# A change to a kernel

A Trainium2 kernel in raw Bass. Each change is traced through the code before it is run; then its result is given, and at the end why.

## The inputs

From the reference program:

~~~python
D_MODEL = 1024
BATCH = 1
SEQ = 128
DEPTH = 2
DEC_BATCH = 1
DEC_SEQ = 256
PAST_LEN = 128
GRID_W = 64
CHUNK = 128
Q_BLOCK = 128
SGU_GROUPS = 4
SGU_WIDTH = 256
MLA_HEADS = 4
MLA_Q_LORA = 256
MLA_KV_LORA = 128
MLA_NOPE = 64
MLA_ROPE = 32
MLA_V = 64
NA_HEADS = 4
NA_HEAD_DIM = 64
NA_WIN_ROWS = 8
NA_WIN_COLS = 16
DIFF_HEADS = 4
DIFF_QK_DIM = 64
DIFF_V_DIM = 2 * DIFF_QK_DIM
N_BRANCHES = 4
PEER_HEADS = 8
PEER_N_KEYS = 128
PEER_N_EXPERTS = PEER_N_KEYS * PEER_N_KEYS
PEER_KEY_DIM = 256
PEER_TOPK = 16
PEER_TOKEN_BLOCK = 128
ROPE_THETA = 10000.0
LN_EPS = 1e-6
NEG_BIG = -1e30
DEEPNORM_ALPHA = (2 * DEPTH) ** 0.25
DEEPNORM_BETA = (8 * DEPTH) ** -0.25
SPLITS = (SGU_WIDTH, SGU_WIDTH,
          MLA_Q_LORA, MLA_KV_LORA, MLA_ROPE,
          NA_HEADS * NA_HEAD_DIM, NA_HEADS * NA_HEAD_DIM, NA_HEADS * NA_HEAD_DIM,
          DIFF_HEADS * 2 * DIFF_QK_DIM, DIFF_HEADS * 2 * DIFF_QK_DIM, DIFF_HEADS * DIFF_V_DIM)
IN_WIDTH = sum(SPLITS)
~~~

The reference program's inputs, by name, type and shape:

~~~text
x_prompt: float32 [1, 128, 1024]
x_sample: float32 [1, 256, 1024]
cache_mla_ckv: float32 [1, 2, 128, 128]
cache_mla_krope: float32 [1, 2, 128, 32]
cache_na_k: float32 [1, 2, 128, 4, 64]
cache_na_v: float32 [1, 2, 128, 4, 64]
cache_diff_k: float32 [1, 2, 128, 4, 128]
cache_diff_v: float32 [1, 2, 128, 4, 128]
c: float32 [1, 1024]
c_ctx: float32 [1024]
w_mod: float32 [2, 1024, 6144]
b_mod: float32 [2, 6144]
w_in: float32 [2, 1024, 3232]
sgu_norm_g: float32 [2, 256]
sgu_w: float32 [2, 4, 128, 128]
sgu_b: float32 [2, 4, 128]
mla_q_norm_g: float32 [2, 256]
mla_w_uq: float32 [2, 256, 384]
mla_kv_norm_g: float32 [2, 128]
mla_w_ukv: float32 [2, 128, 512]
na_rpb: float32 [2, 4, 15, 31]
diff_lambda_q1: float32 [2, 64]
diff_lambda_k1: float32 [2, 64]
diff_lambda_q2: float32 [2, 64]
diff_lambda_k2: float32 [2, 64]
diff_norm_g: float32 [2, 128]
w_branch_a: float32 [2, 256, 1024]
w_branch_b: float32 [2, 256, 1024]
w_branch_c: float32 [2, 256, 1024]
w_branch_d: float32 [2, 512, 1024]
w_gate: float32 [2, 1024, 4096]
b_gate: float32 [2, 4096]
w_out: float32 [2, 1024, 1024]
ln1_g: float32 [2, 1024]
ln1_b: float32 [2, 1024]
peer_w_q: float32 [2, 1024, 2048]
peer_subkeys: float32 [2, 8, 2, 128, 128]
peer_u: float32 [2, 16384, 1024]
peer_v: float32 [2, 16384, 1024]
ln2_g: float32 [2, 1024]
ln2_b: float32 [2, 1024]
~~~

## The kernel

This version passes the check below. Parts that the changes do not touch are left out, as marked.

~~~python
from contextlib import ExitStack
import math
import numpy as np
import concourse.bass as bass
from concourse import mybir
F32 = mybir.dt.float32
I32 = mybir.dt.int32
U32 = mybir.dt.uint32
ALU = mybir.AluOpType
ACT = mybir.ActivationFunctionType
AX = mybir.AxisListType
P = 128
D = 1024
KD = D // P
DEPTH = 2
NT = 3
GRID_W = 64
EPS = 1e-6
ALPHA = (2 * DEPTH) ** 0.25
HEADS = 4
NOPE, ROPE, MV = 64, 32, 64
MQK = NOPE + ROPE
NA_D = 64
DQK, DV = 64, 128
PH, TOPK, NKEYS = 8, 16, 128
NEXP = NKEYS * NKEYS
KSEL = PH * TOPK
NEG_BIG = -1e30
LOWEST = -3.0e38
IN_W = 3232
AU, AV, CQ, CKV, KR, NQ, NK, NV, DQ, DK, DVO = 0, 256, 512, 768, 896, 928, 1184, 1440, 1696, 2208, 2720
C_CKV, C_KR, C_NK, C_NV, C_DK, C_DV, C_W = 0, 128, 160, 416, 672, 1184, 1696
OUT_A, OUT_B, OUT_C, OUT_D = 0, 256, 512, 768
# ... lines 34 to 36 left out
W_SLOT = 1024
W_RING = 6
TT_FIRST = [0, 3, 7, 11]
B_NQ, B_NK, B_DQ, B_DK, TT_BLOCKS = 3, 5, 7, 11, 15
TT_SRC = [[CQ, CQ + 128, CKV], [NQ, NQ + 128, NK, NK + 128],
          [DQ + 128 * i for i in range(4)], [DK + 128 * i for i in range(4)]]
TT_CACHE = {0: [(2, C_CKV)], 1: [(2, C_NK), (3, C_NK + 128)], 3: [(i, C_DK + 128 * i) for i in range(4)]}
BRANCH_K = [2, 2, 2, 4]
HEAD_LAG = 2
P_BUFS = 6
SMALL_UQ, SMALL_KV = 0, 1
S_UKV, S_SW = 0, 512
STAGES = [(0, (0,)), (0, (1, 2)), (1, (0,)), (1, (1, 2))]
LATENT, CONTEXT = (1, 3), (0, 2)
EXPERT_TILES = [(0, 0), (0, 1), (0, 2), (1, 0), (1, 1), (1, 2)]
TILE_NO = {lt: n for n, lt in enumerate(EXPERT_TILES)}
TILES = len(EXPERT_TILES)
ALL_EXPERTS = KSEL * TILES
SMALL = 8
TIGHT, TOGETHER = (0, 3), (4, 5)
PAIR = 2
STEP_EXPERTS = [tuple(range(e, e + PAIR)) for e in range(0, ALL_EXPERTS, PAIR)]
ALL_STEPS = len(STEP_EXPERTS)
STEP_OF = {e: g for g, es in enumerate(STEP_EXPERTS) for e in es}
FIRST_STEP = [STEP_OF[KSEL * n] for n in range(TILES)] + [ALL_STEPS]
def done_at(apart, packed):
    out = []
    for g, es in enumerate(STEP_EXPERTS):
        n = es[0] // KSEL
        at = g + (packed if n in TOGETHER else apart)
        out.append(max(at, out[-1] + (g == FIRST_STEP[n])) if out else at)
    return out
GELU_AT, WTS_AT, DIAG_AT, SUM_AT = done_at(1, 1), done_at(2, 1), done_at(3, 2), done_at(4, 2)
PLACES = SUM_AT[-1] + 1
def steps_at(when):
    out = [[] for _ in range(PLACES)]
    for p, g in enumerate(when):
        out[g].append(p)
    return out
GELU_IN, WTS_IN, DIAG_IN, SUM_IN = steps_at(GELU_AT), steps_at(WTS_AT), steps_at(DIAG_AT), steps_at(SUM_AT)
V_LAG = 6
U_SMALL, V_SMALL, U_MORE, V_MORE = 4, 7, 5, 5
RINGS = U_SMALL + V_SMALL
MORE = 5
PACKED = RINGS // 2 + MORE
CELLS = RINGS + 2 * MORE
MORE_AT = 13184
def row_slots():
    slot, use, before, uses, last = {}, {}, {}, {}, {}
    for n in range(TILES):
        for k in range(KSEL):
            e = KSEL * n + k
            if n not in TOGETHER:
                more = n not in TIGHT
                cu, cv = k % (U_SMALL + U_MORE * more), k % (V_SMALL + V_MORE * more)
                cu = cu if cu < U_SMALL else RINGS + cu - U_SMALL
                cv = U_SMALL + cv if cv < V_SMALL else RINGS + U_MORE + cv - V_SMALL
                takes = [("u", e, cu, (cu,)), ("v", e, cv, (cv,))]
            else:
                c = 2 * ((k + RINGS // 2) % PACKED)
                takes = [("uv", e, CELLS + c // 2, (c, c + 1) if c < RINGS - 1 else (c + 1, c + 2))]
# ... lines 98 to 105 left out
ROW_SLOT, ROW_USE, ROW_BEFORE = row_slots()
def rows_of_dot(e):
    return ("uv" if e // KSEL in TOGETHER else "u", e)
def rows_of_sum(e):
    return ("uv" if e // KSEL in TOGETHER else "v", e)
M_BANKS = 6
HEAD_GROUPS = 4
HG = PH // HEAD_GROUPS
TOPK_PIECES = 15
BEST_PIECE = 11
def spread(ap, axis, n):
    shape = list(ap.shape)
    shape[axis] = n
    return ap.broadcast_to(shape)
def heads_of(m):
    return [(i, kind, h) for kind in "BCD" for i in range(len(STAGES[m][1])) for h in range(HEADS)]
def head_step(m, w):
    heads = heads_of(m)
    scores = [("s", m, w, n) for n in range(2 if heads[w][1] == "D" else 1)] if w < len(heads) else []
    pt = [("pt", m, w - HEAD_LAG)] if 0 <= w - HEAD_LAG < len(heads) else []
    o = [("o", m, w - HEAD_LAG - 1)] if w > HEAD_LAG else []
    return scores, pt + o
def branch_items(m, b):
    ot = [("ot", m, b, k) for k in range(BRANCH_K[b])]
    out = []
    for half in range(2):
        gates = [("gate", m, b, 4 * half + n) for n in range(4)]
        products = [("br", m, b, 4 * half + n) for n in range(4)]
        if half == 0:
            out += {0: ot, 3: gates + ot}.get(b, ot + gates) + products
        else:
            out += gates + products
    if b == 3:
        out[len(out) // 2:len(out) // 2] = [("ln1_rows", m)] + [("gb", m, q) for q in range(2)]
    return out
def gates_first(m):
    return [("gate", m, 0, n) for n in range(4)]
def middle_order(m):
    heads = heads_of(m)
    per = len(heads) // 3
    for w in range(len(heads) + HEAD_LAG + 1):
        p = min(w // per, 2)
        i = w - p * per
        scores, rest = head_step(m, w)
        if i == 0:
# ... lines 151 to 154 left out
            for n, x in enumerate(late):
                share[wait + n * (steps - wait) // len(late)].append(x)
        yield from scores
        yield from share[i]
        yield from rest
def mod_stage(l):
    return CONTEXT[l]
def modt(l, j):
    return ("modt", mod_stage(l), j, l)
def mod_by_vector(l, j):
    return l == 0 and j >= 4
def mod_items(l, parts):
    out, parts = [], list(parts)
    for n, j in enumerate(parts):
        if mod_by_vector(l, j):
            out += [("macc", mod_stage(l), j, k, l) for k in range(2)] + [modt(l, j)]
        else:
            out += [("mod", mod_stage(l), j, l)] + ([modt(l, parts[n - 1])] if n else [])
    return out if mod_by_vector(l, parts[-1]) else out + [modt(l, parts[-1])]
def stage_items(m):
    l, tiles = STAGES[m]
    T = len(tiles)
# ... lines 177 to 209 left out
    def proj(j):
        return [("proj", 1, j, i) for i in range(len(latent))]
# ... lines 212 to 226 left out
WORK = work()
PLACE = {x: n for n, x in enumerate(WORK)}
def cost(x):
    T = len(STAGES[x[1]][1])
    return {"mod": 7, "modt": 1, "macc": 6, "hT": 1, "proj": 7, "norms": 12 * T, "gate": 1.8 * T, "sgu": 1, "tt": 1,
            "mq": 2, "kv": 1, "mqt": 1, "mkt": 1, "s": 1.5, "pt": 1, "o": 1, "ot": 1, "br": 0.6 * T, "outs": 8, "gb": 1.5,
            "mix": 7, "ln1": 9, "h2T": 2, "h2": 1, "pq": 1.8 * T, "ps": 1, "topk": 12 / HEAD_GROUPS}.get(x[0], 0)
def deal(first, last, steps):
    total = sum(cost(x) for x in WORK[first:last])
    out, done, n = [], 0.0, first
    for i in range(len(steps)):
        while n < last and done < total * (i + 1) / len(steps):
            done += cost(WORK[n])
            n += 1
        out.append(n)
    return out
# ... lines 243 to 255 left out
        first, last = PLACE[("topk", m + 1, 0, 1, 2)], begin[min(m + 3, 4)]
# ... lines 257 to 263 left out
def finish_items(n):
    return [("fsum", n)] + [("fg", n, q) for q in range(2)] + [("fin", n)] + [("fl", n, q) for q in range(4)]
FINISH_AT = {SUM_AT[FIRST_STEP[n + 1] - 1]: n for n in range(TILES)}
def program():
    at, g, out = schedule(), 0, []
    for place in range(len(WORK) + 1):
        while g < len(at) and at[g] <= place:
            out.append(("step", g))
            if g in FINISH_AT:
                out += finish_items(FINISH_AT[g])
            g += 1
        out += WORK[place:place + 1]
    return out
PROGRAM = program()
LATENT_SHARE = {"proj": (1, 1), "mix": (1, 1), "pq": (1, 1), "gate": (1, 1), "br": (1, 1), "ps": (1, 1), "h2": (1, 1),
                "s": (2, 3), "pt": (2, 3), "o": (2, 3), "ot": (2, 3), "tt": (2, 3), "kv": (2, 3), "mqt": (2, 3), "mkt": (2, 3)}
def vector_sums():
    at, out = schedule(), []
    for e in range(ALL_EXPERTS):
        k, place = e % KSEL, at[SUM_AT[STEP_OF[e]]]
        x = WORK[place] if place < len(WORK) else ("end", -1)
        n, of = LATENT_SHARE.get(x[0], (0, 1)) if x[1] in LATENT else (0, 1) if x[0] in ("topk", "norms", "ln1") else (1, 4)
        out.append(SMALL <= k and (k + 1) * n // of > k * n // of)
    return out
VECTOR_SUM = vector_sums()
def by_vector(e):
    return VECTOR_SUM[e]
SUM_NO, _sums = [], {True: 0, False: 0}
for _e in range(ALL_EXPERTS):
    SUM_NO.append(_sums[by_vector(_e)])
    _sums[by_vector(_e)] += 1
def sums_before(e, vector):
    return sum(by_vector(i) == vector for i in range(e))
XN_NO, _made = {}, 0
# ... lines 298 to 305 left out
EXPERT_WORK = ("step", "fsum", "fg", "fin", "fl")
FIXED_BY = {"proj": "a", "gate": "a", "sgu": "v", "mq": "v", "kv": "a", "mqt": "v", "mkt": "a", "pt": "a", "ot": "a",
# ... lines 308 to 322 left out
NO_PSUM = ("begin", "macc", "norms", "outs", "ln1_rows", "ln1", "topk", "step", "fsum", "fin")
ITEMS = [x for x in PROGRAM if x[0] not in NO_PSUM]
INDEX = {x: n for n, x in enumerate(ITEMS)}
EVAC_BY = [evacuator(x) for x in ITEMS]
EVAC_COUNT = []
# ... lines 328 to 331 left out
ROWS = [x[1:] for x in WORK if x[0] == "s"]
ROW_NO = {x: n for n, x in enumerate(ROWS)}
LOCAL = {x: n - ROW_NO[(x[0], 0, 0)] for n, x in enumerate(ROWS)}
D_HEADS = [x for x in ROWS if heads_of(x[0])[x[1]][1] == "D" and x[2] == 0]
C_HEADS = [x for x in ROWS if heads_of(x[0])[x[1]][1] == "C" and x[0] in LATENT]
SLOTS = []
# ... lines 338 to 357 left out
SLOT_OF = {s: n for n, s in enumerate(SLOTS)}
HEAD_SLOTS = W_RING + RINGS * D // W_SLOT
HEAD_LAST = max(n for n, s in enumerate(SLOTS) if s[1] == 0)
# ... lines 361 to 391 left out
PACK = ([("mod", j, q) for j in range(12) for q in range(4)] + [("in", j, q) for j in range(7) for q in range(4)]
# ... lines 393 to 395 left out
PACK_OF = {s: n for n, s in enumerate(PACK)}
def slot_width(s):
    if s[0] == "small" and s[2] == SMALL_UQ:
        return 768
    if s[0] == "in":
        return 2 * min(512, IN_W - 512 * s[2])
    return W_SLOT
class Views:
    def __init__(self, work, words, T, base):
# ... lines 405 to 408 left out
        def take(n):
            at[0] += n
            return at[0] - n
        def region(o, n):
            assert o + n <= words
            return work[:, o:o + n]
# ... lines 415 to 462 left out
        small = cands + 2048
        assert HG * 256 <= 1024 and (base or small + 896 <= MORE_AT)
        self.S = [region(scores + 2048 * i, 2048).rearrange("p (c n) -> p c n", c=16) for i in range(T)]
        self.cand, self.eq = region(cands, 1024), region(cands + 1024, 1024)
# ... lines 467 to 472 left out
M_WORDS = 25952
HEAD_BASE = 10560
def build(nc, a, outs):
    with ExitStack() as ctx:
        def sb(name, words, dt=F32):
            return ctx.enter_context(nc.sbuf_tensor(name, [P, words], dt))
        def sem(name):
            return ctx.enter_context(nc.semaphore(name))
# ... lines 481 to 486 left out
        wring = sb("wring", W_RING * W_SLOT)
        stat = sb("stat", 256)
        pstat = sb("pstat", 32)
        work = sb("work", M_WORDS)
        i16 = sb("i16", 256, U32)[:, :].rearrange("p (c k) -> p c k", c=16)
        bi = sb("bi", 256, U32)[:, :].rearrange("p (r n) -> p r n", r=2)
        gates = sb("gates", NT * KSEL)
        experts = sb("experts", NT * KSEL, I32)
        h2a = sb("h2a", D)
        acc = sb("acc", D)
        wdiag = sb("wdiag", SMALL * P)[:, :].rearrange("p (j n) -> p j n", j=SMALL)
        dots = sb("dots", SMALL)
        acts = sb("acts", SMALL)
        wts = sb("wts", SMALL)
        ring = sb("ring", RINGS * D)
        psum = ctx.enter_context(nc.psum_tensor("psum", [P, 8, 512], F32))
        ident = consts[:, K_ID:K_ID + P]
        ones = consts[:, K_ON:K_ON + 1]
        VIEW = [Views(work, M_WORDS, len(tiles), 0 if m else HEAD_BASE) for m, (_, tiles) in enumerate(STAGES)]
        def pair_of_rows(key):
            c = 2 * (ROW_SLOT[key] - CELLS) * D
            return ring[:, c:c + 2 * D] if c + 2 * D <= RINGS * D else work[:, MORE_AT + c - 2 * (RINGS // 2) * D:MORE_AT + c - 2 * (RINGS // 2) * D + 2 * D]
        def row(what, e):
            if e // KSEL not in TOGETHER:
                c = ROW_SLOT[(what, e)] * D
                return ring[:, c:c + D] if c < RINGS * D else work[:, MORE_AT + c - RINGS * D:MORE_AT + c - RINGS * D + D]
            both = pair_of_rows(("uv", e))
            return both[:, 0:D] if what == "u" else both[:, D:2 * D]
        def weights(n, width):
            p = W_PLACE[n]
            if p < W_RING:
                return wring[:, p * W_SLOT:p * W_SLOT + width]
            return ring[:, (p - W_RING) * W_SLOT:(p - W_RING) * W_SLOT + width]
        def h2_of(t):
            return h2a[:, :] if t == 0 else VIEW[LATENT[0]].h2[:, t - 1, :]
        setup_loaded, silu_done = sem("setup_loaded"), sem("silu_done")
        psum_full, dve_evac, act_evac, probs_ready = sem("psum_full"), sem("dve_evac"), sem("act_evac"), sem("probs_ready")
        w_ready = [sem(f"w_ready{i}") for i in range(HEAD_SLOTS)]
        part_used = sem("part_used")
        rows_in, cache_in, bias_in, ln1_in = (sem(n) for n in ("rows_in", "cache_in", "bias_in", "ln1_in"))
        stored, y_stored = sem("stored"), sem("y_stored")
        dve_step = sem("dve_step")
        macc_ready, xn_ready, norms_ready, new_ready, kb_ready = (
            sem(n) for n in ("macc_ready", "xn_ready", "norms_ready", "new_ready", "kb_ready"))
        cols_ready = sem("cols_ready")
        lam_in, lam_out, sq_in, sq_out, psq_in, psq_out = (sem(n) for n in ("lam_in", "lam_out", "sq_in", "sq_out", "psq_in", "psq_out"))
        negmax_ready, weights_ready = sem("negmax_ready"), sem("weights_ready")
        outs_ready, merge_done, x_ready = sem("outs_ready"), sem("merge_done"), sem("x_ready")
        best_ready, gate_exp, experts_ready = sem("best_ready"), sem("gate_exp"), sem("experts_ready")
        got = [sem(f"got{i}") for i in range(CELLS + PACKED)]
        dots_ready, gelu_ready, wts_ready, diags_made, rows_added, rows_acc = (
            sem(n) for n in ("dots_ready", "gelu_ready", "wts_ready", "diags_made", "rows_added", "rows_acc"))
        sums_ready, sums_free = sem("sums_ready"), sem("sums_free")
        def bank(name):
            return psum[:, INDEX[name] % M_BANKS, :]
        def full(eng, name):
            eng.wait_ge(psum_full, INDEX[name] + 1)
        def evacuated(eng, name):
            n = INDEX[name]
            eng.wait_ge({"v": dve_evac, "a": act_evac, "p": probs_ready}[EVAC_BY[n]], probs_count(name) if EVAC_BY[n] == "p" else EVAC_COUNT[n])
        def probs_count(name):
            return ROW_NO[name[1:]] + 1
        def all_evacuated(eng, names_):
            for who in "va":
                last = [n for n in names_ if EVAC_BY[INDEX[n]] == who]
                if last:
                    evacuated(eng, max(last, key=lambda n: INDEX[n]))
        def key_blocks(m):
            return list(range(VIEW[m].blocks))
        with nc.Block() as block:
            @block.sync
            def _(sp):
# ... lines 559 to 565 left out
                for n, s in enumerate(SLOTS):
# ... lines 567 to 576 left out
                    sp.dma_start(weights(n, width), a["wpack"][l, PACK_OF[key], :, 0:width]).then_inc(w_ready[W_PLACE[n]], 16)
                for n, (l, t) in enumerate(EXPERT_TILES):
                    if l == DEPTH - 1:
                        sp.wait_ge(x_ready, n + 1)
# ... lines 581 to 584 left out
            def _(pe):
                pe.wait_ge(setup_loaded, 16 * 7)
                pe.wait_ge(silu_done, 1)
                def slot(s, k):
                    n = SLOT_OF[s]
                    pe.wait_ge(w_ready[W_PLACE[n]], 16 * W_USE[n])
                    return weights(n, slot_width(s)).rearrange("p (k n) -> p k n", k=k)
                def room(name):
                    if INDEX[name] >= M_BANKS:
                        evacuated(pe, ITEMS[INDEX[name] - M_BANKS])
                    return bank(name)
                def expert_step(g):
                    for e in [e for p in SUM_IN[g] for e in STEP_EXPERTS[p] if not by_vector(e)]:
                        if e % KSEL == 0 and e:
                            pe.wait_ge(sums_free, e // KSEL)
                        pe.wait_ge(got[ROW_SLOT[rows_of_sum(e)]], 16 * ROW_USE[rows_of_sum(e)])
                        pe.wait_ge(diags_made, SUM_NO[e] + 1)
                        for q in range(2):
                            last = nc.tensor.matmul(psum[:, 6 + q, :], wdiag[:, SUM_NO[e] % SMALL, :], row("v", e)[:, 512 * q:512 * (q + 1)],
                                                    start=(e % KSEL == 0), stop=False)
                        last.then_inc(rows_added, 1)
                def expert_work(it):
                    kind, n = it[0:2]
                    if kind == "step":
                        expert_step(n)
                    elif kind == "fsum":
                        pe.wait_ge(rows_acc, sums_before(KSEL * (n + 1), True))
                        for q in range(2):
                            last = nc.tensor.matmul(psum[:, 6 + q, :], ident, acc[:, 512 * q:512 * (q + 1)], start=False, stop=True)
                        last.then_inc(sums_ready, 1)
                    elif kind in ("fg", "fl"):
                        l, t = EXPERT_TILES[n]
                        q = it[2]
                        out = room(it)
                        if kind == "fg":
                            evacuated(pe, modt(l, 11))
                        c = min(t, 1)
                        for k in range(4):
                            col = modT[l][:, 40 + 4 * q + k, c:c + 1] if kind == "fg" else cols[:, l, C_L2 + 4 * q + k:C_L2 + 4 * q + k + 1]
                            last = nc.tensor.matmul(out[:, k * P:(k + 1) * P], spread(col, 1, P), ident, start=True, stop=True)
                        last.then_inc(psum_full, 1)
                for it in PROGRAM:
# ... lines 627 to 632 left out
                    T, N = v.T, v.N
# ... lines 634 to 754 left out
                    elif kind == "kv":
# ... lines 756 to 758 left out
                        nc.tensor.matmul(out, v.TT[:, 2, b * P:(b + 1) * P], small[:, S_UKV:S_UKV + 512],
                                         start=True, stop=True).then_inc(psum_full, 1)
                    elif kind == "mqt":
                        i = it[2]
# ... lines 763 to 775 left out
                    elif kind == "s":
# ... lines 777 to 788 left out
                        else:
                            lo = 64 * n
                            q, k = v.TT[lo:lo + 64, B_DQ + h, i * P:(i + 1) * P], v.TT[lo:lo + 64, B_DK + h, 0:nk]
                        nc.tensor.matmul(out[:, 0:nk], q, k, start=True, stop=True).then_inc(psum_full, 1)
                    elif kind == "pt":
                        w = it[2]
# ... lines 795 to 850 left out
                    elif kind == "ps":
                        i, q = it[2:]
                        out = room(it)
                        sub = slot(("sub", m, q // 2), 8)
                        if (i, q) == (0, 0):
                            all_evacuated(pe, [("pq", m, c) for c in range(16)])
                        for n in range(4):
                            c = 4 * q + n
                            last = nc.tensor.matmul(out[:, n * P:(n + 1) * P], v.qT[:, c, i * P:(i + 1) * P], sub[:, c % 8, :], start=True, stop=True)
                        last.then_inc(psum_full, 1)
            @block.scalar
            def _(act):
                act.wait_ge(setup_loaded, 16 * 7)
                nc.scalar.activation(silu, silu, ACT.Silu).then_inc(silu_done, 1)
                def taken(ins):
                    return ins.then_inc(act_evac, 1)
                sq, psq = [0], [0]
                def square_roots(width, scale):
                    sq[0] += 1
                    act.wait_ge(sq_in, sq[0])
                    nc.scalar.activation(stat[:, 16:16 + width], stat[:, 0:width], ACT.Sqrt,
                                         bias=consts[:, K_EPS:K_EPS + 1], scale=scale).then_inc(sq_out, 1)
                def expert_step(g):
                    for p in GELU_IN[g]:
                        es = STEP_EXPERTS[p]
                        act.wait_ge(dots_ready, es[-1] + 1)
                        s = es[0] % SMALL
                        nc.scalar.activation(acts[:, s:s + len(es)], dots[:, s:s + len(es)], ACT.Gelu).then_inc(gelu_ready, 1)
                    for p in DIAG_IN[g]:
                        act.wait_ge(wts_ready, p + 1)
                        for e in STEP_EXPERTS[p]:
                            if by_vector(e):
                                continue
                            d = SUM_NO[e]
                            if d >= SMALL:
                                act.wait_ge(rows_added, d - SMALL + 1)
                            nc.scalar.activation(wdiag[:, d % SMALL, :], ident, ACT.Identity, scale=wts[:, e % SMALL:e % SMALL + 1])\
                                .then_inc(diags_made, 1)
                def expert_work(it):
                    kind, n = it[0:2]
                    if kind == "step":
                        expert_step(n)
                    elif kind == "fg":
                        q = it[2]
                        if q == 0:
                            act.wait_ge(sums_ready, n + 1)
                        full(act, it)
                        taken(nc.scalar.copy(acc[:, 512 * q:512 * (q + 1)], bank(it)))
                    elif kind == "fin":
                        psq[0] += 1
                        act.wait_ge(psq_in, psq[0])
                        nc.scalar.activation(pstat[:, 1:2], pstat[:, 0:1], ACT.Sqrt, bias=consts[:, K_EPS:K_EPS + 1]).then_inc(psq_out, 1)
                def shift_scale(it, sh, sc):
                    kind, m, i, q = it
                    l, tiles = STAGES[m]
                    c = min(tiles[0], 1)
                    full(act, it)
                    evacuated(act, modt(l, 3 if kind == "hT" else 9))
                    for k in range(4):
                        n = 4 * q + k
                        last = nc.scalar.activation(VIEW[m].hT[:, n, i * P:(i + 1) * P], bank(it)[:, k * P:(k + 1) * P], ACT.Identity,
                                                    bias=modT[l][:, sh + n, c:c + 1], scale=modT[l][:, sc + n, c:c + 1])
                    taken(last)
                for it in PROGRAM:
# ... lines 915 to 920 left out
                    T, N = v.T, v.N
                    if kind == "begin":
                        if m in CONTEXT:
                            if m:
                                full(act, ("ps", m - 1, len(STAGES[m - 1][1]) - 1, 3))
                            act.dma_start(rows[:, :], a["rows"][l:l + 1, 0:R_L1G].broadcast_to([P, R_L1G])).then_inc(rows_in, 16)
                        square_roots(T, 1.0)
# ... lines 928 to 930 left out
                    elif kind == "mod" and EVAC_BY[INDEX[it]] == "a":
# ... lines 932 to 934 left out
                        else:
                            act.wait_ge(experts_ready, HEAD_GROUPS * TILE_NO[(l, 0)])
                            act.wait_ge(cols_ready, DEPTH)
                        taken(nc.scalar.copy(v.modacc[0:2, it[2] % 2, :], bank(it)[0:2, :]))
                    elif kind == "modt" and EVAC_BY[INDEX[it]] == "a":
# ... lines 940 to 942 left out
                        for n in range(4):
                            last = nc.scalar.activation(modT[l_][:, 4 * j + n, :], bank(it)[:, 2 * n:2 * n + 2], ACT.Identity,
                                                        bias=cols[:, l_, C_BM + 4 * j + n:C_BM + 4 * j + n + 1])
                        taken(last)
# ... lines 947 to 951 left out
                    elif kind == "norms":
                        if m in LATENT:
                            act.wait_ge(experts_ready, HEAD_GROUPS * (TILE_NO[(l, 0)] + 1))
                            if l:
                                act.wait_ge(x_ready, 3)
# ... lines 957 to 959 left out
                        if m in CONTEXT:
                            act.wait_ge(lam_in, l + 1)
                            nc.scalar.activation(stat[:, 48:50], stat[:, 46:48], ACT.Exp).then_inc(lam_out, 1)
                            act.wait_ge(new_ready, l + 1)
                            for n, (c, width) in enumerate([(CKV, 128), (KR, 32), (NK, 256), (NV, 256), (DK, 512), (DVO, 512)]):
                                act.dma_start(outs[2 + n][l], v.proj[:, 0, c:c + width]).then_inc(stored, 16)
                    elif kind == "gate":
# ... lines 967 to 973 left out
                        elif i == 0:
                            act.wait_ge(cols_ready, DEPTH)
                            evacuated(act, modt(l, 9))
                        taken(nc.scalar.activation(v.sg[:, n % 4, :], bank(it)[:, 0:N], ACT.Tanh, scale=0.5,
                                                   bias=cols[:, l, C_BG + i:C_BG + i + 1]))
                    elif kind == "tt" and it[3]:
# ... lines 980 to 995 left out
                    elif kind == "s":
# ... lines 997 to 1003 left out
                        if what == "C" and m in LATENT:
                            src, scale = v.nbs[:, C_HEADS.index((m, w, 0)) % 2, 0:nk], 1.0
                        else:
                            src, scale = bank(it)[:, 0:nk], (MQK if what == "B" else 64) ** -0.5
                        nc.scalar.activation(v.PB[r % P_BUFS][:, 0:nk], src, ACT.Exp, bias=stat[:, 64 + r:65 + r], scale=scale,
                                             accum_out=stat[:, 112 + r:113 + r]).then_inc(probs_ready, 1)
                    elif kind == "pt":
                        w = it[2]
# ... lines 1012 to 1042 left out
                    elif kind == "topk" and it[4] == BEST_PIECE:
                        t = tiles[it[2]]
                        act.wait_ge(best_ready, HEAD_GROUPS * TILE_NO[(l, t)] + it[3] + 1)
                        gt = gates[:, t * KSEL + it[3] * HG * TOPK:t * KSEL + (it[3] + 1) * HG * TOPK]
                        nc.scalar.activation(gt, gt, ACT.Exp).then_inc(gate_exp, 1)
            @block.vector
            def _(dve):
                dve.wait_ge(setup_loaded, 16 * 7)
                steps = [0]
                def step(ins):
                    steps[0] += 1
                    ins.then_inc(dve_step, 1)
                def sync():
                    dve.wait_ge(dve_step, steps[0])
                def link(ins):
                    step(ins)
                    sync()
                def taken(ins):
                    return ins.then_inc(dve_evac, 1)
                sq, psq = [0], [0]
                def roots(width):
                    sync()
                    sq[0] += 1
                    dve.sem_inc(sq_in, 1)
                    dve.wait_ge(sq_out, sq[0])
                    link(nc.vector.reciprocal(stat[:, 32:32 + width], stat[:, 16:16 + width]))
                bn = stat[:, 160:256]
                def mean_var(slot_, src, width):
                    nb = (width + 511) // 512
                    part = bn[:, 12 * (slot_ % 3):12 * (slot_ % 3) + 6 * nb]
                    for i in range(nb):
                        step(nc.vector.bn_stats(part[:, 6 * i:6 * i + 6], src[:, i * (width // nb):(i + 1) * (width // nb)]))
                    sync()
                    link(nc.vector.bn_aggr(bn[:, 36 + 2 * slot_:38 + 2 * slot_], part))
                    step(nc.vector.tensor_copy(stat[:, slot_:slot_ + 1], bn[:, 37 + 2 * slot_:38 + 2 * slot_]))
                def expert_step(g):
                    for e in [e for p in SUM_IN[g] for e in STEP_EXPERTS[p] if by_vector(e)]:
                        add_row(e)
                    if g < ALL_STEPS:
                        n = STEP_EXPERTS[g][0] // KSEL
                        l, t = EXPERT_TILES[n]
                        if g == FIRST_STEP[n]:
                            m = [n_ for n_, (l_, ts) in enumerate(STAGES) if l_ == l and t in ts][0]
                            evacuated(dve, ("h2", m, STAGES[m][1].index(t), 0))
                            evacuated(dve, ("h2", m, STAGES[m][1].index(t), 1))
                        for e in STEP_EXPERTS[g]:
                            u, key = row("u", e), rows_of_dot(e)
                            dve.wait_ge(got[ROW_SLOT[key]], 16 * ROW_USE[key])
                            nc.vector.tensor_tensor_reduce(u, u, h2_of(t), 1.0, 0.0, ALU.mult, ALU.add,
                                                           dots[:, e % SMALL:e % SMALL + 1]).then_inc(dots_ready, 1)
                    for p in WTS_IN[g]:
                        e, size = STEP_EXPERTS[p][0], len(STEP_EXPERTS[p])
                        s, tk = e % SMALL, EXPERT_TILES[e // KSEL][1] * KSEL + e % KSEL
                        dve.wait_ge(gelu_ready, p + 1)
                        if e >= SMALL:
                            dve.wait_ge(diags_made, sums_before(e - SMALL + size, False))
                        if e >= SMALL and sums_before(e - SMALL + size, True):
                            dve.wait_ge(rows_acc, sums_before(e - SMALL + size, True))
                        nc.vector.tensor_tensor(wts[:, s:s + size], acts[:, s:s + size], gates[:, tk:tk + size], ALU.mult).then_inc(wts_ready, 1)
                def add_row(e):
                    n, w, v_row = e // KSEL, wts[:, e % SMALL:e % SMALL + 1], row("v", e)
                    dve.wait_ge(wts_ready, STEP_OF[e] + 1)
                    dve.wait_ge(got[ROW_SLOT[rows_of_sum(e)]], 16 * ROW_USE[rows_of_sum(e)])
                    if SUM_NO[e] == sums_before(KSEL * n, True):
                        if n:
                            dve.wait_ge(sums_ready, n)
                        ins = nc.vector.tensor_scalar(acc[:, :], v_row, w, None, ALU.mult)
                    else:
                        dve.wait_ge(rows_acc, SUM_NO[e])
                        ins = nc.vector.scalar_tensor_tensor(out=acc[:, :], in0=v_row, scalar=w, in1=acc[:, :], op0=ALU.mult, op1=ALU.add)
                    ins.then_inc(rows_acc, 1)
                def expert_work(it):
                    kind, n = it[0:2]
                    if kind == "step":
                        expert_step(n)
                        return
                    l, t = EXPERT_TILES[n]
                    xt = x[:, t, :]
                    if kind == "fg":
                        q = it[2]
                        if q == 0:
                            dve.wait_ge(sums_ready, n + 1)
                        evacuated(dve, it)
                        link(nc.vector.tensor_tensor(psum[:, 6 + q, :], psum[:, 6 + q, :], acc[:, 512 * q:512 * (q + 1)], ALU.mult))
                        xs = x[:, t, 512 * q:512 * (q + 1)]
                        link(nc.vector.scalar_tensor_tensor(out=xs, in0=xs, scalar=ALPHA, in1=psum[:, 6 + q, :], op0=ALU.mult, op1=ALU.add))
                        if q:
                            dve.sem_inc(sums_free, 1)
                    elif kind == "fin":
                        for i in range(2):
                            step(nc.vector.bn_stats(pstat[:, 8 + 6 * i:14 + 6 * i], xt[:, 512 * i:512 * (i + 1)]))
                        sync()
                        link(nc.vector.bn_aggr(pstat[:, 20:22], pstat[:, 8:20]))
                        link(nc.vector.tensor_copy(pstat[:, 0:1], pstat[:, 21:22]))
                        psq[0] += 1
                        dve.sem_inc(psq_in, 1)
                        dve.wait_ge(psq_out, psq[0])
                        link(nc.vector.reciprocal(pstat[:, 2:3], pstat[:, 1:2]))
                    elif kind == "fl":
                        q = it[2] % 2
                        xs = xt[:, 512 * q:512 * (q + 1)]
                        full(dve, it)
                        if it[2] < 2:
                            ins = nc.vector.scalar_tensor_tensor(out=xs, in0=xs, scalar=pstat[:, 20:21], in1=bank(it), op0=ALU.subtract, op1=ALU.mult)
                        else:
                            evacuated(dve, ("fl", n, q))
                            ins = nc.vector.scalar_tensor_tensor(out=xs, in0=xs, scalar=pstat[:, 2:3], in1=bank(it), op0=ALU.mult, op1=ALU.add)
                        taken(ins)
                        if it[2] == 3:
                            evacuated(dve, it)
                            dve.sem_inc(x_ready, 1)
                def normalised(m, i, k):
                    nc.vector.tensor_scalar(VIEW[m].xn[:, i, :], x[:, STAGES[m][1][i], :], bn[:, 36 + 2 * k:37 + 2 * k], stat[:, 32 + k:33 + k],
                                            ALU.subtract, ALU.mult).then_inc(xn_ready, 1)
                def shift_scale(it, sh, sc):
                    kind, m, i, q = it
                    l, tiles = STAGES[m]
                    c = min(tiles[0], 1)
                    full(dve, it)
                    evacuated(dve, modt(l, 3 if kind == "hT" else 9))
                    for k in range(4):
                        n = 4 + k
                        last = nc.vector.tensor_scalar(VIEW[m].hT[:, n, i * P:(i + 1) * P], bank(it)[:, k * P:(k + 1) * P],
                                                       modT[l][:, sc + n, c:c + 1], modT[l][:, sh + n, c:c + 1], ALU.mult, ALU.add)
                    taken(last)
# ... lines 1168 to 1188 left out
                def rotate(dst, src, t, groups, half, kc, ks, hold):
                    cs = spread(consts[:, kc + (t - 1) * half:kc + t * half].unsqueeze(1), 1, groups)
                    sn = spread(consts[:, ks + (t - 1) * half:ks + t * half].unsqueeze(1), 1, groups)
                    x1, x2 = src[:, :, 0:half], src[:, :, half:2 * half]
                    bufs = [hold[:, i * groups * half:(i + 1) * groups * half].rearrange("p (g n) -> p g n", g=groups) for i in range(4)]
                    for b_, (u, w) in zip(bufs, [(x1, cs), (x2, sn), (x2, cs), (x1, sn)]):
                        step(nc.vector.tensor_tensor(b_, u, w, ALU.mult))
                    sync()
                    step(nc.vector.tensor_tensor(dst[:, :, 0:half], bufs[0], bufs[1], ALU.subtract))
                    return nc.vector.tensor_tensor(dst[:, :, half:2 * half], bufs[2], bufs[3], ALU.add)
                def norms(m):
                    v, (l, tiles) = VIEW[m], STAGES[m]
                    T = v.T
# ... lines 1202 to 1236 left out
                    if m in CONTEXT:
# ... lines 1238 to 1241 left out
                        sync()
                        link(nc.vector.tensor_reduce(stat[:, 46:48], rows[:, R_LAM:R_LAM + 256].rearrange("p (i n) -> p i n", i=2)[:, :, 0:64],
                                                     AX.X, ALU.add))
                        dve.sem_inc(lam_in, 1)
                        dve.wait_ge(lam_out, l + 1)
                        link(nc.vector.tensor_tensor(stat[:, 50:51], stat[:, 49:50], stat[:, 48:49], ALU.subtract))
                        link(nc.vector.tensor_tensor(stat[:, 51:52], stat[:, 50:51], cols[:, l, C_LI:C_LI + 1], ALU.subtract))
                        link(nc.vector.tensor_scalar(rows[:, R_DG:R_DG + P], rows[:, R_DG:R_DG + P], cols[:, l, C_LI + 1:C_LI + 2], None, ALU.mult))
                def ln1(m, i):
                    v, (l, tiles) = VIEW[m], STAGES[m]
                    xt = x[:, tiles[i], :]
                    if i == 0:
                        dve.wait_ge(ln1_in, 16 * (m + 1))
                    mean_var(0, xt, D)
                    roots(1)
                    link(nc.vector.scalar_tensor_tensor(out=xt, in0=xt, scalar=bn[:, 36:37], in1=v.ln1[:, 0:D], op0=ALU.subtract, op1=ALU.mult))
                    link(nc.vector.scalar_tensor_tensor(out=xt, in0=xt, scalar=stat[:, 32:33], in1=v.ln1[:, D:2 * D], op0=ALU.mult, op1=ALU.add))
                    mean_var(0, xt, D)
                    roots(1)
                    normalised(m, i, 0)
# ... lines 1262 to 1281 left out
                def top_experts(m, i, g):
                    v, (l, tiles) = VIEW[m], STAGES[m]
                    t = tiles[i]
                    h0, n0 = g * HG, g * HG * TOPK
                    nc_, nh = slice(2 * h0, 2 * h0 + 2 * HG), slice(n0, n0 + HG * TOPK)
                    cand, v16, i16f, best = v.cand[:, 0:256 * HG], v.v16, v.i16f, v.best
                    eq, selA, selB = v.eq[:, 0:256 * HG], v.selA[:, nh], v.selB[:, nh]
                    if g == 0:
                        all_evacuated(dve, [("ps", m, i, q) for q in range(4)])
                    yield from top16(2 * HG, lambda c: v.S[i][:, 2 * h0 + c, :], lambda c: v16[:, 2 * h0 + c, :], lambda c: i16[:, 2 * h0 + c, :])
                    yield
                    step(nc.vector.tensor_copy(i16f[:, nc_, :], i16[:, nc_, :]))
                    vv = v16.rearrange("p (h m) k -> p h m k", m=2)
                    for h in range(HG):
                        step(nc.vector.tensor_tensor(cand[:, 256 * h:256 * (h + 1)].rearrange("p (a b) -> p a b", a=16),
                                                     spread(vv[:, h0 + h, 0, :].unsqueeze(2), 2, 16),
                                                     spread(vv[:, h0 + h, 1, :].unsqueeze(1), 1, 16), ALU.add))
                    sync()
                    yield
                    bv = bi[:, 0, :].rearrange("p (h k) -> p h k", h=PH)
                    yield from top16(HG, lambda h: cand[:, 256 * h:256 * (h + 1)], lambda h: best[:, h0 + h, :], lambda h: bv[:, h0 + h, :])
                    yield
                    gt = gates[:, t * KSEL + n0:t * KSEL + n0 + HG * TOPK].rearrange("p (h k) -> p h k", h=HG)
                    bg = best[:, h0:h0 + HG, :]
                    nc.vector.tensor_tensor(gt, bg, spread(bg[:, :, 0:1], 2, TOPK), ALU.subtract).then_inc(best_ready, 1)
                    link(nc.vector.tensor_scalar(bi[:, 1, nh], bi[:, 0, nh], 4, None, ALU.logical_shift_right))
                    link(nc.vector.tensor_copy(selA, bi[:, 1, nh]))
                    link(nc.vector.tensor_scalar(bi[:, 1, nh], bi[:, 0, nh], 15, None, ALU.bitwise_and))
                    link(nc.vector.tensor_copy(selB, bi[:, 1, nh]))
                    yield
                    iota = spread(consts[:, K_IO:K_IO + 16].unsqueeze(1), 1, HG * TOPK)
                    ii = i16f.rearrange("p (h m) k -> p h m k", m=2)
                    for k, sel in ((0, selA), (1, selB)):
                        e3 = eq.rearrange("p (n k) -> p n k", n=HG * TOPK)
                        link(nc.vector.tensor_tensor(e3, spread(sel.unsqueeze(2), 2, 16), iota, ALU.is_equal))
                        for h in range(HG):
                            eh = eq[:, 256 * h:256 * (h + 1)].rearrange("p (n k) -> p n k", n=TOPK)
                            step(nc.vector.tensor_tensor(eh, eh, spread(ii[:, h0 + h, k, :].unsqueeze(1), 1, TOPK), ALU.mult))
                        sync()
                        link(nc.vector.tensor_reduce(sel, e3, AX.X, ALU.add))
                        yield
                    link(nc.vector.scalar_tensor_tensor(out=selA, in0=selA, scalar=float(NKEYS), in1=selB, op0=ALU.mult, op1=ALU.add))
                    link(nc.vector.tensor_scalar(selA, selA, cols[:, l, C_LO:C_LO + 1], None, ALU.add))
                    nc.vector.tensor_copy(experts[:, t * KSEL + n0:t * KSEL + n0 + HG * TOPK], selA).then_inc(experts_ready, 1)
                    dve.wait_ge(gate_exp, HEAD_GROUPS * TILE_NO[(l, t)] + g + 1)
                    link(nc.vector.tensor_reduce(stat[:, 0:HG], gt, AX.X, ALU.add))
                    link(nc.vector.reciprocal(stat[:, 32:32 + HG], stat[:, 0:HG]))
                    link(nc.vector.tensor_tensor(gt, gt, spread(stat[:, 32:32 + HG].unsqueeze(2), 2, TOPK), ALU.mult))
                    yield
                for l in range(DEPTH):
                    for lo in (8, 32):
                        c = cols[:, l, C_BM + lo:C_BM + lo + 8]
                        step(nc.vector.tensor_scalar(c, c, 1.0, None, ALU.add))
                    c = cols[:, l, C_BG:C_BG + 32]
                    nc.vector.tensor_scalar(c, c, 0.5, None, ALU.mult).then_inc(cols_ready, 1)
                sync()
                choosing = {}
                for it in PROGRAM:
                    if it[0] in EXPERT_WORK:
                        expert_work(it)
                        continue
                    kind, m = it[0], it[1]
                    v = VIEW[m]
                    l, tiles = STAGES[m]
                    T, N = v.T, v.N
                    if kind == "begin":
                        if l:
                            dve.wait_ge(x_ready, max(TILE_NO[(l - 1, t)] for t in tiles) + 1)
                        for i in range(T):
# ... lines 1351 to 1359 left out
                    elif kind == "modt" and EVAC_BY[INDEX[it]] == "v":
                        j, l_ = it[2:]
                        full(dve, it)
                        taken(nc.vector.tensor_tensor(modT[l_][:, 4 * j:4 * j + 4, :], bank(it)[:, 0:8].rearrange("p (n c) -> p n c", c=2),
                                                      spread(cols[:, l_, C_BM + 4 * j:C_BM + 4 * j + 4].unsqueeze(2), 2, 2), ALU.add))
                    elif kind in ("hT", "h2T"):
                        if it[3] == 1:
# ... lines 1367 to 1387 left out
                    elif kind == "mq":
                        i = it[2]
                        if i == 0:
                            if m in LATENT:
                                dve.wait_ge(cache_in, 16 * (l + 1))
                            for b in range(v.blocks):
                                src = spread((v.cache[:, C_KR:C_KR + 32] if b == T else v.proj[:, b, KR:KR + 32]).unsqueeze(1), 1, HEADS)
                                step(nc.vector.tensor_copy(v.KB[:, b, :, NOPE:MQK], src))
                            sync()
# ... lines 1397 to 1416 left out
                    elif kind == "s":
# ... lines 1418 to 1423 left out
                        if what == "C" and m in LATENT:
# ... lines 1425 to 1431 left out
                            evacuated(dve, it)
                            nc.vector.tensor_reduce(nm, v.nbs[:, c % 2, :], AX.X, ALU.max, negate=True).then_inc(negmax_ready, 1)
                        else:
                            link(nc.vector.tensor_reduce(nm, bank(it)[:, 0:nk], AX.X, ALU.max, negate=True))
# ... lines 1436 to 1517 left out
            def _(pool):
                pool.wait_ge(setup_loaded, 16 * 7)
                def ask(what, e):
                    key = (what, e)
                    for was, b in ROW_BEFORE[key]:
                        if was == "u":
                            pool.wait_ge(dots_ready, b + 1)
                        else:
                            pool.wait_ge(rows_acc if by_vector(b) else rows_added, SUM_NO[b] + 1)
                    at = EXPERT_TILES[e // KSEL][1] * KSEL + e % KSEL
                    index = bass.IndirectOffsetOnAxis(ap=experts[:, at:at + 1], axis=0)
# ... lines 1529 to 1534 left out
                for n in range(TILES):
# ... lines 1536 to 1539 left out
                    for k in range(KSEL):
                        e = KSEL * n + k
                        if k % (HG * TOPK) == 0:
                            pool.wait_ge(experts_ready, e // (HG * TOPK) + 1)
                        if n in TOGETHER:
                            ask("uv", e)
# ... lines 1546 to 1550 left out
_OUTS = [(1, 128, 1024), (1, 256, 1024), (2, 128, 128), (2, 128, 32), (2, 128, 256), (2, 128, 256), (2, 128, 512), (2, 128, 512)]
_SHAPES = [(1, 128, 1024), (1, 256, 1024), (1, 2, 128, 128), (1, 2, 128, 32), (1, 2, 128, 4, 64), (1, 2, 128, 4, 64),
           (1, 2, 128, 4, 128), (1, 2, 128, 4, 128)]
def shape_constants():
# ... lines 1555 to 1560 left out
    c[:, K_MA:K_MA + 256] = np.tile(np.where(inside, 0.0, NEG_BIG), (2, 4))
# ... lines 1562 to 1567 left out
        row, cc = (tok // GRID_W).astype(np.float32), (tok % GRID_W).astype(np.float32)
# ... lines 1569 to 1575 left out
    def put(key, block):
        pack[:, PACK_OF[key], :, 0:block.shape[-1]] = block
    def rows_of(w, col, width, k0, nk):
        block = w[:, k0 * P:(k0 + nk) * P, col:col + width].reshape(DEPTH, nk, P, width)
        return block.transpose(0, 2, 1, 3).reshape(DEPTH, P, nk * width)
# ... lines 1581 to 1625 left out
def kernel(**inputs):
    import concourse.bacc as _bacc
    from concourse.bass_utils import run_bass_kernel_spmd as _run
    nc = _bacc.Bacc("TRN2", target_bir_lowering=False, num_devices=1)
    arrays = {f"in_{n}": w for n, w in layouts({k: np.asarray(w) for k, w in inputs.items()}).items()}
    a = {n[3:]: nc.dram_tensor(n, w.shape, F32, kind="ExternalInput").ap() for n, w in arrays.items()}
    outs = [nc.dram_tensor(f"out_{i}", s, F32, kind="ExternalOutput").ap() for i, s in enumerate(_OUTS)]
    build(nc, a, outs)
    r = _run(nc, [arrays], core_ids=[0])
    return tuple(r.results[0][f"out_{i}"].reshape(s) for i, s in enumerate(_SHAPES))
~~~

## The check

Each version is built for the chip and then run in the instruction-level simulator with its race detector on. The run must end, and the outputs must be finite and agree with the reference within bounds. A version can fail by a data race, a semaphore race, a deadlock, NaN or inf, wrong values, a read of memory that it has not written, or a refusal by the build. The simulator fills memory that was never written with NaN and refuses most reads of bytes that still belong to an earlier tile.

## Change 1, to the kernel above

~~~diff
--- before.py
+++ after.py
@@ -66,14 +66,14 @@
         at = g + (packed if n in TOGETHER else apart)
         out.append(max(at, out[-1] + (g == FIRST_STEP[n])) if out else at)
     return out
-GELU_AT, WTS_AT, DIAG_AT, SUM_AT = done_at(1, 1), done_at(2, 1), done_at(3, 2), done_at(4, 2)
+WTS_AT, DIAG_AT, SUM_AT = done_at(1, 1), done_at(2, 2), done_at(3, 2)
 PLACES = SUM_AT[-1] + 1
 def steps_at(when):
     out = [[] for _ in range(PLACES)]
     for p, g in enumerate(when):
         out[g].append(p)
     return out
-GELU_IN, WTS_IN, DIAG_IN, SUM_IN = steps_at(GELU_AT), steps_at(WTS_AT), steps_at(DIAG_AT), steps_at(SUM_AT)
+WTS_IN, DIAG_IN, SUM_IN = steps_at(WTS_AT), steps_at(DIAG_AT), steps_at(SUM_AT)
 V_LAG = 6
 U_SMALL, V_SMALL, U_MORE, V_MORE = 4, 7, 5, 5
 RINGS = U_SMALL + V_SMALL
@@ -532,7 +532,7 @@
         lam_in, lam_out, sq_in, sq_out, psq_in, psq_out = (sem(n) for n in ("lam_in", "lam_out", "sq_in", "sq_out", "psq_in", "psq_out"))
         negmax_ready, weights_ready = sem("negmax_ready"), sem("weights_ready")
         outs_ready, merge_done, x_ready = sem("outs_ready"), sem("merge_done"), sem("x_ready")
-        best_ready, gate_exp, experts_ready = sem("best_ready"), sem("gate_exp"), sem("experts_ready")
+        best_ready, gate_exp, gates_ready, experts_ready = (sem(n) for n in ("best_ready", "gate_exp", "gates_ready", "experts_ready"))
         got = [sem(f"got{i}") for i in range(CELLS + PACKED)]
         dots_ready, gelu_ready, wts_ready, diags_made, rows_added, rows_acc = (
             sem(n) for n in ("dots_ready", "gelu_ready", "wts_ready", "diags_made", "rows_added", "rows_acc"))
@@ -871,7 +871,7 @@
                     nc.scalar.activation(stat[:, 16:16 + width], stat[:, 0:width], ACT.Sqrt,
                                          bias=consts[:, K_EPS:K_EPS + 1], scale=scale).then_inc(sq_out, 1)
                 def expert_step(g):
-                    for p in GELU_IN[g]:
+                    for p in WTS_IN[g]:
                         es = STEP_EXPERTS[p]
                         act.wait_ge(dots_ready, es[-1] + 1)
                         s = es[0] % SMALL
@@ -886,6 +886,16 @@
                                 act.wait_ge(rows_added, d - SMALL + 1)
                             nc.scalar.activation(wdiag[:, d % SMALL, :], ident, ACT.Identity, scale=wts[:, e % SMALL:e % SMALL + 1])\
                                 .then_inc(diags_made, 1)
+                    for p in WTS_IN[g]:
+                        es = STEP_EXPERTS[p]
+                        act.wait_ge(gelu_ready, p + 1)
+                        act.wait_ge(gates_ready, es[0] // (HG * TOPK) + 1)
+                        if es[0] >= SMALL and sums_before(es[-1] + 1 - SMALL, True):
+                            act.wait_ge(rows_acc, sums_before(es[-1] + 1 - SMALL, True))
+                        for e in es:
+                            s, tk = e % SMALL, EXPERT_TILES[e // KSEL][1] * KSEL + e % KSEL
+                            last = nc.scalar.activation(wts[:, s:s + 1], acts[:, s:s + 1], ACT.Identity, scale=gates[:, tk:tk + 1])
+                        last.then_inc(wts_ready, 1)
                 def expert_work(it):
                     kind, n = it[0:2]
                     if kind == "step":
@@ -1085,20 +1095,13 @@
                             m = [n_ for n_, (l_, ts) in enumerate(STAGES) if l_ == l and t in ts][0]
                             evacuated(dve, ("h2", m, STAGES[m][1].index(t), 0))
                             evacuated(dve, ("h2", m, STAGES[m][1].index(t), 1))
+                        if STEP_EXPERTS[g][-1] >= SMALL:
+                            dve.wait_ge(gelu_ready, STEP_OF[STEP_EXPERTS[g][-1] - SMALL] + 1)
                         for e in STEP_EXPERTS[g]:
                             u, key = row("u", e), rows_of_dot(e)
                             dve.wait_ge(got[ROW_SLOT[key]], 16 * ROW_USE[key])
                             nc.vector.tensor_tensor_reduce(u, u, h2_of(t), 1.0, 0.0, ALU.mult, ALU.add,
                                                            dots[:, e % SMALL:e % SMALL + 1]).then_inc(dots_ready, 1)
-                    for p in WTS_IN[g]:
-                        e, size = STEP_EXPERTS[p][0], len(STEP_EXPERTS[p])
-                        s, tk = e % SMALL, EXPERT_TILES[e // KSEL][1] * KSEL + e % KSEL
-                        dve.wait_ge(gelu_ready, p + 1)
-                        if e >= SMALL:
-                            dve.wait_ge(diags_made, sums_before(e - SMALL + size, False))
-                        if e >= SMALL and sums_before(e - SMALL + size, True):
-                            dve.wait_ge(rows_acc, sums_before(e - SMALL + size, True))
-                        nc.vector.tensor_tensor(wts[:, s:s + size], acts[:, s:s + size], gates[:, tk:tk + size], ALU.mult).then_inc(wts_ready, 1)
                 def add_row(e):
                     n, w, v_row = e // KSEL, wts[:, e % SMALL:e % SMALL + 1], row("v", e)
                     dve.wait_ge(wts_ready, STEP_OF[e] + 1)
@@ -1326,7 +1329,7 @@
                     dve.wait_ge(gate_exp, HEAD_GROUPS * TILE_NO[(l, t)] + g + 1)
                     link(nc.vector.tensor_reduce(stat[:, 0:HG], gt, AX.X, ALU.add))
                     link(nc.vector.reciprocal(stat[:, 32:32 + HG], stat[:, 0:HG]))
-                    link(nc.vector.tensor_tensor(gt, gt, spread(stat[:, 32:32 + HG].unsqueeze(2), 2, TOPK), ALU.mult))
+                    nc.vector.tensor_tensor(gt, gt, spread(stat[:, 32:32 + HG].unsqueeze(2), 2, TOPK), ALU.mult).then_inc(gates_ready, 1)
                     yield
                 for l in range(DEPTH):
                     for lo in (8, 32):
~~~

### Trace

**1. The diff in order.**
- Step tables: `GELU_AT` goes. `WTS_AT` is g+1, `DIAG_AT` g+2, `SUM_AT` g+3 apart and g+2 packed. `FINISH_AT`, `VECTOR_SUM`, `ITEMS` and `INDEX` derive from these.
- New semaphore `gates_ready`.
- Scalar engine: the Gelu loop runs over `WTS_IN`. After the diag loop, a new loop multiplies `acts` by `gates` into `wts` and increments `wts_ready`.
- Vector engine: a `gelu_ready` wait before the dots. The `wts` product goes, with its waits on `gelu_ready`, `diags_made` and `rows_acc`.
- `top_experts`: the last gate product increments `gates_ready` instead of being linked.

**2. Tables by hand.** There are 384 steps of two experts, and `FIRST_STEP` = 0, 64, 128, 192, 256, 320, 384.
- Step 0: WTS 1, DIAG 2, SUM 3. Step 100: 101, 102, 103. Step 383: 384, 385, 385. `PLACES` is 386, as before, since the packed sum lag was already 2.
- From tile 3 to tile 4: step 255 has SUM 258, step 256 has max(258, 259) = 259, step 257 has max(259, 259) = 259.
- Tile 0 finishes after step 66 and tile 1's first sum is at 67. Tile 3 finishes at 258 against 259. Tile 4's last sum is at 321 and tile 5's first at 322.

No `fsum` meets a row of the next tile. The body of `schedule` is left out; whether it names `GELU_AT` is not visible.

**3. Can scalar-engine order block itself?** Its diag loop comes before the new product loop and waits `wts_ready, p + 1`. The product of p is in step p+1 and its diag in step p+2, always strictly later. In step 1, Gelu 0 runs, no diag, product 0 makes `wts_ready` 1. In step 2, Gelu 1, then diag 0 waits for 1, then product 1. In step 385 the diag of 383 waits for 384, made in step 384. No self-block.

**4. `dots` reuse.** Eight columns, so expert 8 overwrites column 0. At g=4, `STEP_EXPERTS[4][-1]` is 9, and the wait is `gelu_ready >= STEP_OF[1] + 1` = 1. Gelu 0 sits in scalar step 1. At g=100 the wait is for 97, made in scalar step 97. At g=383 it is 380. This replaces the order that the removed product's `gelu_ready` wait gave, and covers both columns. Gelu p itself waits `dots_ready, es[-1] + 1`, from vector step p, one step earlier.

**5. `acts`: read after write, and reuse.** The product waits `gelu_ready, p + 1`, incremented by Gelu p itself, so the same-engine read after write is held by a completion count. Gelu p overwrites columns that product p-4 read; both are on the scalar queue, and the `wts_ready` wait before diag p-4 in step p-2 covers that product's read. Writer and reader are no longer on two engines.

**6. `wts` reuse, after three removed waits.** Readers of a column are the diag on the scalar engine and `add_row` on the vector engine.
- Diag p-4 is in step p-2, the new write in step p+1 of the same queue, so the removed `diags_made` wait has no cross-engine pair left, and the product's own `gelu_ready` wait, for Gelu p issued behind that diag, covers the diag's read.
- For `add_row` the new loop waits `rows_acc >= sums_before(es[-1] + 1 - SMALL, True)`. For p=10, `es` is (20, 21) and the count covers experts 0..13, exactly the prior users of columns 4 and 5. For p=4, `es` (8, 9) gives experts 0 and 1, none by vector since `SMALL <= k` is required, so the wait is skipped correctly.
- Is there a cycle? Vector sums of p-4 are in step at most p-1, and the scalar wait is in step p+1. `add_row` waits `wts_ready` from a step earlier than its sum. Every edge points back in program order.

**7. Two activations, one increment.** Only `last` increments `wts_ready`. The first product is earlier on the same FIFO, and `shift_scale` uses the same shape. The consumer waits for p+1, after both have been issued and the second completed. `wts_ready` is now incremented by one engine only, in order of p.

**8. `gates` before the product.** Group size is `HG * TOPK` = 32. Expert 0 waits for 1, expert 32 for 2, expert 766 for 766//32 + 1 = 24. Six tiles of four groups give 24 increments. A pair never straddles a group, as 32 is even. The increment is on the final normalising product, so raw exponentials cannot be read. Does the wait deadlock? The expert's dot needs its row, which needs `experts_ready`. The `experts` copy and the gate product have no yield between them, and the `gate_exp` they need comes from the scalar item at `BEST_PIECE`, earlier than the last piece. The scalar product comes one step after the dot.

**9. `gates` reuse between layers.** The columns go by t, so stage 2 rewrites what layer 0 used, and the reader is now on another engine. The vector engine at `begin` of a layer-1 stage waits `x_ready`, which follows its own `sums_ready` wait in `fg`. `sums_ready` follows all PE sums of the tile, each behind `diags_made`, each diag behind `wts_ready`. Experts summed by vector have an explicit `wts_ready` wait. So every layer-0 read of those columns is over first.

**10. The dropped link.** The product reads `stat[:, 32:34]`, whose reciprocal was linked, and `gt`, whose exponential was awaited. Nothing printed on the vector engine reads `gt` afterwards. Later writers of `stat[:, 32:...]` are vector reciprocals, issued behind it in the same FIFO, and they follow other linked instructions. The uncounted instruction leaves `steps` and `dve_step` equal.

**11. Earlier sums.** Sums at g+3 need v rows sooner. At step g the vector engine wants at most v of 2g-5. If v is asked six experts behind u, that request follows u of 2g+1, which needs dots up to 2g-3, done in step g-2. No cycle, though `ask`'s callers are partly left out. `wdiag`: diag d waits `rows_added >= d-7`, whose expert is at least four steps back and summed a step before at the latest. `acc`: next tile's first vector sum has k at least 8, SUM at FIRST+7 (FIRST+6 packed), while the finish follows step FIRST+2, so `fg` has read `acc` and PE's `sums_free` wait for FIRST+3 follows `fg` in order.

**12. Legality.** `ACT.Identity` with a [P, 1] fp32 SBUF scale on a [P, 1] input has the form of the diag instruction. The values are the same product. One more semaphore is small against the 256 on the core, of which some are reserved.

**13. Weighing.** No failure follows from printed lines. The riskiest access is the scalar engine's write of `wts` against `add_row`'s read; the `rows_acc` wait closes it. Next is the layer-1 rewrite of `gates`, closed through `x_ready`. Remaining doubt lies in the unseen schedule and slot code. The forecast is a pass.

Verdict before the run: it passes the check (chance of passing: 85 in 100).

### Result

The version passed the check. It also gave the right result on a Trainium2 chip.

## Why change 1 passed

A near version failed with a data race:

~~~text
RaceCondition: Single-core race (core 0)
WRITE(dots) without proper synchronization with prior op READ(dots) which is Activation instruction #155, but this WRITE is only synchronized with Activation instructions through #154.
Prior Instruction I-9141 : ACT Activation wait:S[dots_ready]>=8 out=[dt.float32@acts_set+6:[[8, 128], [1, 2]]] in=[dt.float32@dots_set+6:[[8, 128], [1, 2]], 0, 1, 0] func=ActivationFunctionType.Gelu  update:S[gelu_ready]++1
[cut]
~~~

From that version to this one:

~~~diff
--- before.py
+++ after.py
@@ -1096,4 +1096,6 @@
                             evacuated(dve, ("h2", m, STAGES[m][1].index(t), 0))
                             evacuated(dve, ("h2", m, STAGES[m][1].index(t), 1))
+                        if STEP_EXPERTS[g][-1] >= SMALL:
+                            dve.wait_ge(gelu_ready, STEP_OF[STEP_EXPERTS[g][-1] - SMALL] + 1)
                         for e in STEP_EXPERTS[g]:
                             u, key = row("u", e), rows_of_dot(e)
~~~

The change moves the `wts` product off the vector engine, and that product's `dve.wait_ge(gelu_ready, p + 1)` had also kept the dots from overrunning Gelu. `dots` has eight columns, and `ask` waits on `dots_ready`, not on `gelu_ready`, before a slot whose last reader was a dot is filled again. The added `dve.wait_ge(gelu_ready, STEP_OF[STEP_EXPERTS[g][-1] - SMALL] + 1)` restores the order: at g=7 it waits for `gelu_ready` 4, the increment of Gelu 3, before experts 14 and 15 write columns 6 and 7.

The near version lacks only that wait. Its message names I-9141, a Gelu waiting `dots_ready` >= 8 and reading two elements at +6: step 3, experts 6 and 7. The unordered write to `dots` is likely the dot of expert 14; the message does not identify it. Its order reached only Activation #154, one short of the Gelu.

In the kernel before the change, vector step 6 waited for `gelu_ready` 5 before step 7's dots. The deciding rule comes from the code and the message: a write on one engine needs a wait that covers the earlier read on another.

The other new crossings are held by `wts_ready` and `rows_acc` for `wts`, by `gates_ready` for the gates, and by the vector engine's own `sums_ready` and `wts_ready` waits, which come before `x_ready`, for their reuse in layer 1.

The trace in hindsight. The forecast was right. Step 4 decided it: its waits 1, 97 and 380 recount correctly, and it names the protection that the removed product gave.

Step 6, "exactly the prior users of columns 4 and 5": for p=10 those are experts 12 and 13; the count over 0..13 covers them and more. Step 11, "the finish follows step FIRST+2": before tile 5 it follows step 321, which is FIRST+1, and tile 5's first sum is at step 322, FIRST+2 and not FIRST+3, as step 2's own numbers show. Step 11, "at most v of 2g-5": that holds for the lag of three steps; in the packed tiles 4 and 5 the lag is two, and step g sums experts up to 2g-3. None of these changes the outcome.

Step 2 left `schedule` open, and step 11 guessed at the use of the row lag, resting on left-out lines. The pass settles both for this build in the simulator; the chip run gave the right result.

To carry over. When a computation moves to another engine, list the waits that leave with it and check every small ring that they ordered indirectly; here the `gelu_ready` wait of the `wts` product also guarded the reuse of `dots`.
